# A change to a kernel

A Trainium2 kernel in Tile. Each change is traced through the code before it is run; then its result is given, and at the end why.

## The inputs

From the reference program:

~~~python
D_MODEL = 1024
BATCH = 1
SEQ = 1024
DEPTH = 1
RET_HEADS = 4
RET_DK = 256
RET_DV = 512
RET_CHUNK = 128
RET_QK_W = RET_HEADS * RET_DK
RET_V_W = RET_HEADS * RET_DV
ATT_GROUPS = ((128, 1), (512, 4), (2048, 16))
N_ATT_GROUPS = len(ATT_GROUPS)
ATT_HEADS_PER_GROUP = 4
ATT_HEAD_DIM = 128
ATT_GROUP_W = ATT_HEADS_PER_GROUP * ATT_HEAD_DIM
N_ATT_HEADS = N_ATT_GROUPS * ATT_HEADS_PER_GROUP
REL_BUCKETS = 32
REL_MAX_DIST = 2048
D_FF = 4 * D_MODEL
N_BRANCHES = 2
RMS_EPS = 1e-6
GN_EPS = 1e-5
ROPE_BASE = 10000.0
IN_SIZES = ([RET_QK_W, RET_QK_W, RET_V_W, RET_V_W]
            + [ATT_GROUP_W] * (3 * N_ATT_GROUPS)
            + [D_MODEL] * N_BRANCHES)
IN_COLS = sum(IN_SIZES)
IN_OFFSETS = [sum(IN_SIZES[:i + 1]) for i in range(len(IN_SIZES) - 1)]
kernel_name = "hybrid_retention_dilated_attn_block"
_drawn_inputs = setup_inputs
def setup_inputs(seed: int = 0) -> dict:
    key = jax.random.key(seed)
    ks = jax.random.split(key, 18)
    nrm = jax.random.normal
    f32 = jnp.float32
    return {
        "x": nrm(ks[0], (BATCH, SEQ, D_MODEL), f32),
        "c": nrm(ks[1], (BATCH, D_MODEL), f32),
        "w_ada": nrm(ks[2], (DEPTH, D_MODEL, 6 * D_MODEL), f32) * D_MODEL ** -0.5,
        "b_ada": nrm(ks[3], (DEPTH, 6 * D_MODEL), f32) * 0.02,
        "norm1_g": 1.0 + 0.02 * nrm(ks[4], (DEPTH, D_MODEL), f32),
        "w_in": nrm(ks[5], (DEPTH, D_MODEL, IN_COLS), f32) * D_MODEL ** -0.5,
        "rel_bias": nrm(ks[6], (REL_BUCKETS, N_ATT_HEADS), f32) * 0.5,
        "ret_gn_g": 1.0 + 0.02 * nrm(ks[7], (DEPTH, RET_V_W), f32),
        "ret_gn_b": 0.02 * nrm(ks[8], (DEPTH, RET_V_W), f32),
        "w_ret_out": nrm(ks[9], (DEPTH, RET_V_W, D_MODEL), f32) * RET_V_W ** -0.5,
        "w_att_out": nrm(ks[10], (DEPTH, ATT_GROUP_W, D_MODEL), f32) * ATT_GROUP_W ** -0.5,
        "w_o": nrm(ks[11], (DEPTH, D_MODEL, D_MODEL), f32) * D_MODEL ** -0.5,
        "norm2_g": 1.0 + 0.02 * nrm(ks[12], (DEPTH, D_MODEL), f32),
        "w_ff1": nrm(ks[13], (DEPTH, D_MODEL, D_FF), f32) * D_MODEL ** -0.5,
        "w_ff2": nrm(ks[14], (DEPTH, D_FF, D_MODEL), f32) * D_FF ** -0.5,
        "norm_f_g": 1.0 + 0.02 * nrm(ks[15], (D_MODEL,), f32),
    }
def setup_inputs(seed=0):
    import zlib
    import numpy as np
    out = dict(_drawn_inputs(seed))
    spreads = {}
    factors = {'norm1_g': 5.291,
     'ret_gn_g': 21.418,
     'ret_gn_b': 21.525,
     'norm2_g': 13.749,
     'norm_f_g': 21.063,
     'rel_bias': 14.762}
    for name, (base, spread) in spreads.items():
        noise = np.random.default_rng([zlib.crc32(name.encode()), seed]).standard_normal(out[name].shape)
        drawn = base * np.exp(spread * noise) if base else spread * noise
        out[name] = __import__('jax').numpy.asarray(drawn.astype(out[name].dtype))
    for name, factor in factors.items():
        out[name] = (out[name] * factor).astype(out[name].dtype)
    return out
~~~

## The kernel

This version passes the check below. Parts that the changes do not touch are left out, as marked.

~~~python
import itertools
import math
from contextlib import ExitStack
import numpy as np
import concourse.bass as bass
import concourse.tile as tile
from concourse import mybir
from concourse._compat import with_exitstack
F32 = mybir.dt.float32
F32R = mybir.dt.float32r
AF = mybir.ActivationFunctionType
ALU = mybir.AluOpType
AX = mybir.AxisListType
P = 128
D = 1024
S = 1024
NK = D // P
# ... lines 18 to 28 left out
GATES = tuple(i for i in range(16) if not any(i in c for c in COVER))
# ... lines 30 to 35 left out
CS_MH = 141
# ... lines 37 to 44 left out
class Steps:
# ... lines 46 to 50 left out
        self.marks.append(sum(len(loads) for loads, _, _ in self.steps))
    def add(self, body, loads=(), manual=False):
        self.steps.append((list(loads), body, manual))
# ... lines 54 to 107 left out
def block_kernel(ctx, tc, io, stop=None, dbg=None):
    nc = tc.nc
    ctx.enter_context(tc.manual_schedule())
    def fv(t):
        return t.bitcast(F32)
    dram = ctx.enter_context(tc.tile_pool(name="dram", bufs=1, space=bass.MemoryType.DRAM))
    cst = ctx.enter_context(tc.tile_pool(name="cst", bufs=1))
    wraw = ctx.enter_context(tc.tile_pool(name="wraw", bufs=3))
    whl = ctx.enter_context(tc.tile_pool(name="whl", bufs=3))
# ... lines 117 to 136 left out
    pad = cst.tile([P, 2 * NK], F32, name="ng2")
# ... lines 138 to 142 left out
    mhalf = ct[:, CS_MH:CS_MH + 8]
# ... lines 144 to 147 left out
        lo = whl.tile([P, 1024], F32R, tag="wl", name=raw.name + "l")
# ... lines 149 to 152 left out
    def mm3(outs, w, xs, first, last, skip=False):
# ... lines 154 to 165 left out
    class Blocks:
# ... lines 167 to 171 left out
        def prep(self, *items):
            for q, n in items:
                b11, b12 = self.raw[q, 1][:, :512], self.raw[q, 1][:, 512:]
                b21, b22 = self.raw[q, 2][:, :512], self.raw[q, 2][:, 512:]
# ... lines 176 to 191 left out
        def flush(self):
            if self.low:
                _, _, t, src = self.low
# ... lines 195 to 226 left out
        def run(self, items, sums, before=lambda q, n: None, after=lambda q, n: None, ahead=()):
            for q, n in items:
# ... lines 229 to 232 left out
                while sums and len(self.slots) > 1:
                    self.prep(sums.pop(0))
                self.flush()
                if n not in ahead:
# ... lines 237 to 252 left out
    def x4(name, dt=F32):
        return xpool.tile([P, 1024], dt, tag="x", bufs=26, name=name)
    xt = [x4(f"xt{k}") for k in range(NK)]
    rb1 = x4("rb1")
    onehot = [x4("onehot0"), x4("onehot1")]
    rows = [x4("rows"), onehot[1][:, 384:]]
    brow_d = [dram.tile([12, 384], F32, name=f"browd{g}") for g in range(3)]
    bias_d = [[dram.tile([P, 384], F32, name=f"biasd{g}_{a}") for a in range(4)] for g in range(3)]
    early = {}
    def early_load(k):
        for i in (SC1 + k, SH1 + k):
            early[i] = x4(f"em{i}")
            nc.sync.dma_start(early[i], io["w_ada"][i])
        nc.sync.dma_start(xt[k], io["xT"][k])
# ... lines 267 to 274 left out
    def rstd_of(ss, name, pool):
        nb = ss.shape[1]
        rs = pool.tile([P, 8], F32, tag="rs", bufs=2, name=name + "rs")
        nc.vector.tensor_scalar(rs[:, :nb], ss, 1.0 / D, RMS_EPS, op0=ALU.mult, op1=ALU.add)
        nc.gpsimd.tensor_tensor(rs[:, :nb], rs[:, :nb], mhalf[:, :nb], op=ALU.pow)
# ... lines 280 to 290 left out
    first = {"lows": []}
    def bias_cut(t, g):
        return t[0][:, 384 * g:384 * g + 384] if g < 2 else t[1][:, :384]
    def startup(issue, prepare, limits):
        limits = iter(limits)
        first["release"] = lambda: issue(next(limits))
        crow, orow = x4("crow")[:1], x4("orow")[:1, :P]
        nc.vector.memset(rel[32:33], 1.0)
        nc.vector.memset(orow, 1.0)
        nc.sync.dma_start(crow, io["c"])
        xn = [x4(f"xn{b}") for b in range(NC)]
        for b in range(NC):
            nc.sync.dma_start(xn[b], io["x"][b])
            if b == 1:
                nc.sync.dma_start(rel[:32], io["rel_bias"])
                for g in range(3):
                    nc.sync.dma_start(bias_cut(onehot, g)[:33], io["onehot"][:, 384 * g:384 * g + 384])
            if b == 4:
                nc.sync.dma_start(ct, io["cst"])
                nc.sync.dma_start(vec, io["vec"])
# ... lines 311 to 326 left out
        first["rb"] = [rstd_bcast(rs, 4 * j, 4, f"n1{j}") for j in range(2)]
# ... lines 328 to 332 left out
        first["lows"].pop(0)()
# ... lines 334 to 344 left out
    def mod1(k, parts=(SC1, SH1)):
        for i in parts:
            i += k
            t = early[i]
            nc.vector.scalar_tensor_tensor(t, t, 1.0, cb, op0=ALU.mult, op1=ALU.mult, accum_out=mods[:, i:i + 1])
    def mod_prep(i):
        def prep(raw):
            nc.vector.scalar_tensor_tensor(raw, raw, 1.0, cb, op0=ALU.mult, op1=ALU.mult,
# ... lines 353 to 355 left out
    def mod_load(i):
        return io["w_ada"][i], mod_prep(i)
    def h1_mods(k):
        sh = mods[:, SH1 + k:SH1 + k + 1]
        nc.vector.tensor_add(sh, sh, vec[:, VC_BADA + SH1 + k:VC_BADA + SH1 + k + 1])
        nc.vector.scalar_tensor_tensor(a1[:, k:k + 1], mods[:, SC1 + k:SC1 + k + 1], bs1[:, k:k + 1],
                                       vec[:, VC_N1 + k:VC_N1 + k + 1], op0=ALU.add, op1=ALU.mult)
    def h1_scale(k, j=None):
        ts = slice(0, S) if j is None else slice(512 * j, 512 * j + 512)
        t = xt[k][:, ts]
        nc.vector.scalar_tensor_tensor(t, t, a1[:, k:k + 1], rb1 if j is None else first["rb"][j],
                                       op0=ALU.mult, op1=ALU.mult)
        nc.scalar.activation(hh[k][:, ts], t, AF.Identity, bias=mods[:, SH1 + k:SH1 + k + 1])
    def h1_low(k):
        nc.vector.scalar_tensor_tensor(hl[k], xt[k], mods[:, SH1 + k:SH1 + k + 1], fv(hh[k]),
                                       op0=ALU.add, op1=ALU.subtract)
# ... lines 372 to 379 left out
    def at(gen, n, call):
        for i, _ in enumerate(gen):
# ... lines 382 to 384 left out
    def drain(gen):
        for _ in gen:
            pass
    def weave(main, n, fill, m, lag=0, rest=True):
        done = 0
        for i, _ in enumerate(main):
# ... lines 391 to 395 left out
    ret_ctx = ExitStack()
    R = {}
    def open_ret():
        x_ctx.close()
        R["p"] = ret_ctx.enter_context(tc.tile_pool(name="ret", bufs=1, reuse_waits="tile"))
        R["state"] = R["p"].tile([P, 2, DV], F32, name="state")
        R["sh"] = R["p"].tile([P, 2, DV], F32R, name="stateh")
        R["sl"] = R["p"].tile([P, 2, DV], F32R, name="statel")
    def etile(name, dt=F32):
        return R["p"].tile([P, 1024], dt, tag="E", bufs=12, name=name)
    y_d = dram.tile([P, 4, 8, 512], F32, name="y")
# ... lines 407 to 431 stand in the diff
        dma_sum(yt_d["t3"], b12, b22)
        dma_sum(yt_d["t2"], yt_d["t1"], b22)
        dma_sum(yt_d["t4"], yt_d["t2"], b21)
    hd = {}
    NG = H * NC
    qk_d = [dram.tile([P, 4, S], F32, name=f"qkd{h}") for h in range(H)]
    v_d = [dram.tile([P, NC, 2, DV], F32, name=f"vd{h}") for h in range(H)]
    def fetch(i):
        h, c = divmod(i, NC)
        if i > 1:
            hd["qk", i] = R["p"].tile([P, 4, C], F32, tag="qk", bufs=4, name=f"qk{h}{c}")
        elif i == 0:
            t = whl.tile([P, 1024], F32, tag="wl", name="qk01").rearrange("p (a b c) -> p a b c", a=2, b=4)
            for j in range(2):
                hd["qk", j] = t[:, j]
                nc.sync.dma_start(t[:, j], qk_d[0][:, :, j * C:(j + 1) * C])
        if i > 1:
            nc.sync.dma_start(hd["qk", i], qk_d[h][:, :, c * C:(c + 1) * C])
        if i > 0:
            v = R["p"].tile([P, 2, DV], F32R, tag="V", bufs=4, name=f"v{h}{c}")
        else:
            v = whl.tile([P, 1024], F32R, tag="wh", name="v00").rearrange("p (a b) -> p a b", a=2)
        hd["v", i] = v
        nc.sync.dma_start(fv(v), v_d[h][:, c])
    def flat(ps):
        return ps.rearrange("p a b -> p (a b)")
    def jit_qk(i):
        src = hd["qk", i]
        if i > 1:
            t = R["p"].tile([P, 2, 4, C], F32R, tag="j", bufs=2, name=f"j{i}")
        else:
            t = whl.tile([P, 1024], F32R, tag=("wh", "wl")[i], name=f"j{i}")
            t = t.rearrange("p (a b c) -> p a b c", a=2, b=4)
        nc.scalar.copy(t[:, 0], src)
        nc.gpsimd.tensor_sub(t[:, 1], src, fv(t[:, 0]))
        hd["j", i] = t
    def s_kt(i):
# ... lines 469 to 491 left out
        if pk is not None:
# ... lines 493 to 496 left out
            nc.vector.scalar_tensor_tensor(flat(kl), flat(pk), kd, fv(flat(kh)), op0=ALU.mult, op1=ALU.subtract)
# ... lines 498 to 518 left out
    def chunk(h, c, ahead, w=None):
        p = R["p"]
        g = NC * h + c
        if g + 3 < NG:
            fetch(g + 3)
# ... lines 524 to 540 left out
        for i, kv in enumerate(kvs):
            if c == 0:
                nc.vector.tensor_copy(st[:, i, :], kv)
            else:
                nc.vector.scalar_tensor_tensor(st[:, i, :], st[:, i, :], float(GAMMA[h] ** C), kv,
                                               op0=ALU.mult, op1=ALU.add)
        ahead(2)
# ... lines 548 to 559 left out
        if g + 2 < NG:
            jit_qk(g + 2)
# ... lines 562 to 570 left out
        nc.vector.tensor_scalar(gr, ba[:, 1:2], ct[:, CS_QD2 + h:CS_QD2 + h + 1], GN_EPS, op0=ALU.mult, op1=ALU.add)
        nc.gpsimd.tensor_tensor(gr, gr, mhalf[:, 0:1], op=ALU.pow)
        nc.vector.tensor_mul(gr, gr, ct[:, CS_QD + h:CS_QD + h + 1])
        on = p.tile([P, DV], F32, tag="on", bufs=1, name=f"onm{h}{c}")
        nc.vector.tensor_scalar(on, po, ba[:, 0:1], gr, op0=ALU.subtract, op1=ALU.mult)
# ... lines 576 to 583 left out
    va_d = [dram.tile([S, 512], F32, name=f"vad{g}") for g in range(3)]
    aq_d = {(p, g, a): dram.tile([P, S], F32, name=f"aqd{p}{g}{a}") for p in range(2) for g in range(3) for a in range(2)}
    h12_d = [dram.tile([P, 2, 512], F32, name=f"h12d{m}") for m in range(4)]
    av = {}
    def av_k(g, k, w):
# ... lines 589 to 602 left out
        for c in range(NC) if k == NK - 1 else ():
            if c % 2 == 0:
                t = x4(f"avo{g}{c}")
# ... lines 606 to 608 left out
    def split_first(raw):
        hi = whl.tile([P, 1024], F32R, tag="wh", name=raw.name + "h")
        lo = whl.tile([P, 1024], F32R, tag="wl", name=raw.name + "l")
        nc.scalar.copy(hi, raw)
        first["lows"].append(lambda: nc.vector.tensor_sub(lo, raw, fv(hi)))
        return hi, lo
    split_first.weight = True
    def av_first(kk):
        def body(ahead, w):
            for k in (2 * kk, 2 * kk + 1):
                if k == 0:
                    for j, rb in enumerate(first["rb"]):
                        nc.scalar.copy(rb1[:, 512 * j:512 * j + 512], rb)
                if k % 2 == 0:
                    ahead(1)
                if k + 1 < NK:
                    h1_mods(k + 1)
                    h1_scale(k + 1)
                    if first["lows"]:
                        first["lows"].pop(0)()
# ... lines 629 to 631 left out
                    elif k + 2 < NK:
# ... lines 633 to 638 left out
                if k == 3:
                    first["release"]()
# ... lines 641 to 643 left out
                if k == NK - 1:
                    ahead(1)
                    if first["lows"]:
                        first["lows"].pop(0)()
                    nc.sync.dma_start(cs, io["cossin"])
                    nc.sync.dma_start(decay, io["decay"])
        return body
    XA = {}
    for m in range(4):
        XA["11", m] = hh[2 * m][:, :512], hl[2 * m][:, :512]
        XA["21", m] = hh[2 * m + 1][:, :512], hl[2 * m + 1][:, :512]
        XA["22", m] = hh[2 * m + 1][:, 512:], hl[2 * m + 1][:, 512:]
        XA["t4", m] = hh[2 * m][:, 512:], hl[2 * m][:, 512:]
    def sums_of_h(name):
        low = None
        for m in range(4):
# ... lines 660 to 666 left out
            elif name == "t3":
                r = e1
                nc.vector.scalar_tensor_tensor(r, e1, dsh1[:, m:m + 1], o1, op0=ALU.add, op1=ALU.subtract)
            elif name == "t2":
                r = o1
                nc.vector.scalar_tensor_tensor(r, o1, sh, e0, op0=ALU.add, op1=ALU.add)
            else:
                r = o0
                nc.vector.scalar_tensor_tensor(r, o0, sh, o1, op0=ALU.add, op1=ALU.subtract)
            if name != "t4":
                t = x4(f"xa{name}{m}", F32R)
                XA[name, m] = t[:, :512], t[:, 512:]
            if low:
                nc.vector.tensor_sub(low[0], low[1], fv(low[2]))
            hi, lo = XA[name, m]
# ... lines 682 to 684 left out
    def av_step(g, kk):
        def body(w):
# ... lines 687 to 699 left out
            if (g, kk) == (2, 1):
                BA.prep((0, "11"), (0, "s1"))
            if (g, kk) == (2, 2):
                a_load(1, 1)
                a_load(1, 2)
                BA.prep((0, "s3"), (0, "s2"))
# ... lines 706 to 709 left out
    PAIRS = [{"r": r_pairs, "a": a_pairs, "g": g_pairs}[i].pop(0) for i in "rargrargrargrargaa"]
    NA = len(PAIRS)
    OA = {}
    def a_load(q, part):
        pair = PAIRS[q]
        src = io[{"g": "w_gate2", "a": "w_aq"}.get(pair[0]) or f"w_r{pair[1]}"]
        i = 2 * pair[1] + pair[2] if pair[0] == "a" else pair[-1]
        if q == 0 or q % 2 == 0 and part == 2:
            r = x4(f"wa{q}{part}")
# ... lines 719 to 722 left out
    def a_place(kind, name):
        return x4(name, F32R) if kind == "x" else whl.tile([P, 1024], F32R, tag=kind, name=name)
    def a_two(name):
        t = x4(name)
# ... lines 727 to 730 left out
    def a_out(q, n, x, y=None):
        pair = PAIRS[q]
        if q not in OA:
            OA[q] = [x4(f"qa{q}{i}") for i in range(2)]
# ... lines 735 to 739 left out
        elif pair[0] == "a" and pair[1] == 2:
# ... lines 741 to 749 left out
        if n in ("12", "21"):
            if pair[0] == "g":
                dst = gate_d[GATES[2 * pair[1] + i]]
            elif pair[0] == "a":
                dst = aq_d[pair[2], pair[1], i]
            else:
                return
            nc.sync.dma_start(dst, OA[q][i])
    def rotate(q):
        _, t, h = PAIRS[q]
        u, v = BA.t[q]
        for hf in range(2):
            hs = slice(512 * hf, 512 * hf + 512)
            x1, x2, cos, sin = OA[q][0][:, hs], OA[q][1][:, hs], cs[:, 0, hs], cs[:, 1, hs]
            for f, o, x, y in ((nc.vector.tensor_mul, u, x2, sin), (nc.vector.tensor_mul, v, x1, sin),
                               (nc.vector.tensor_mul, x1, x1, cos), (nc.vector.tensor_mul, x2, x2, cos),
                               (nc.vector.tensor_sub, x1, x1, u), (nc.vector.tensor_add, x2, x2, v)):
                f(o, x, y)
                yield
        for i in range(2):
            nc.sync.dma_start(qk_d[h][:, 2 * (t == "k") + i], OA[q][i])
    gate_d = [dram.tile([P, S], F32, name=f"gated{i}") for i in range(16)]
# ... lines 772 to 778 stand in the diff
        def before(q, n):
            if n == ORDER[0] and q + 2 < NA:
                for part in (1, 2):
# ... lines 782 to 787 stand in the diff
                while turns:
                    drain(turns.pop())
                turns.append(rotate(q))
            if q == NA - 1 and n in ("12", "s4"):
                v_load(n == "s4")
            if q == NA - 1 and n == "22":
                for j in range(2):
                    v_w(0, j)
        BA.run([(q, n) for q in range(NA) for n in ORDER], sums, before, after)
        while turns:
            drain(turns.pop())
        values(ahead)
    VPLAN = {"11": ("11", 1, "a"), "12": ("21", 1, "b"), "s1": ("t1", 1, "c"), "s2": ("t2", -1, "a"),
             "s3": ("t3", -1, "a"), "22": ("t4", -1, "a"), "s4": ("22", 1, "c")}
    VSEQ = [(hp, n) for hp in range(2) for n in VPLAN]
    V = {"post": []}
    def v_place(i, part, j):
        name = f"vw{part}{i}{j}"
        return whl.tile([P, 1024], F32R, tag="w" + part, name=name) if i % 3 == 1 and i < 13 else x4(name, F32R)
    def v_load(i):
# ... lines 808 to 814 stand in the diff
        V["w", i, j] = hi, lo
        V["low", i, j] = lo, hi, sign
    def v_low(i, j):
        lo, hi, sign = V.pop(("low", i, j))
        if sign > 0:
            nc.vector.tensor_sub(lo, fv(lo), fv(hi))
        else:
            nc.vector.scalar_tensor_tensor(lo, fv(lo), -1.0, fv(hi), op0=ALU.mult, op1=ALU.subtract)
    def v_mm(i, p):
        hp, n = VSEQ[i]
        x, _, bank = VPLAN[n]
        new = n in ("11", "12", "s1")
        if new:
            V["ps", bank, p] = ps_s(f"v{bank}{hp}{p}")
        for m in range(4):
            xh, xl = (t[:, p * P:p * P + P] for t in XA[x, m])
            wh, wl = (t[:, 512 * (m % 2):512 * (m % 2) + 512] for t in V["w", i, m // 2])
            mm3([V["ps", bank, p]], (xh, xl), [(wh, wl)], new and m == 0, m == 3, True)
    def v_post(i, p):
        hp, n = VSEQ[i]
        ps = V["ps", VPLAN[n][2], p]
        if n == "11":
            V["r", p] = x4(f"vr{hp}{p}", F32R)
        r1, r2 = (fv(V["r", p])[:, 512 * j:512 * j + 512] for j in range(2))
        if n in ("11", "s2"):
            nc.scalar.copy(r1, ps)
            return
        if n == "s1":
# ... lines 843 to 849 stand in the diff
            nc.vector.scalar_tensor_tensor(t[:, 1], ps, -1.0, fv(t[:, 0]), op0=ALU.mult, op1=ALU.subtract)
        else:
            src, dst = {"12": (r1, r1), "s3": (r2, r2), "s4": (r1, r2)}[n]
            (nc.vector.tensor_sub if n == "s3" else nc.vector.tensor_add)(dst, src, ps)
            nc.scalar.copy(t[:, 0], dst)
            nc.vector.tensor_sub(t[:, 1], dst, fv(t[:, 0]))
        blk = {"12": "11", "s4": "12", "s3": "22", "22": "21"}[n]
        nc.sync.dma_start(v_d[2 * hp + int(blk[0]) - 1][:, p + 4 * (int(blk[1]) - 1)], fv(t))
    def values(ahead):
        last = len(VSEQ) - 1
        for j in range(2):
            v_low(0, j)
        for i, (hp, n) in enumerate(VSEQ):
            if i + 2 <= last:
                v_load(i + 2)
            for p in range(4):
                v_mm(i, p)
                if V["post"]:
                    v_post(*V["post"].pop())
                V["post"].append((i, p))
                if p < 2 and i < last:
                    v_w(i + 1, p)
                    if p:
# ... lines 873 to 890 stand in the diff
            fetch(g)
        s_kt(0)
        banks(False)
    for kk in range(4):
        steps.add(av_first(kk), [(io["w_av"][kk], split_first)], manual=True)
    for g in (1, 2):
        for kk in range(4):
            steps.add(av_step(g, kk), [(io["w_av"][4 * g + kk], split_first if (g, kk) == (1, 0) else split_w)])
    steps.mark()
    steps.add(queries_keys, manual=True)
    later_mods = [G1 + k for k in range(NK)] + [SH2 + k for k in range(NK)] + \
                 [SC2 + k for k in range(NK)] + [G2 + k for k in range(NK)]
    for h in range(H):
        for c in range(NC):
            steps.add((lambda h, c: lambda ahead, *w: chunk(h, c, ahead, *w))(h, c),
                      ([wsplit(io["w_rg"][4 * h + c // 2])] if c % 2 == 0 else []) + [mod_load(later_mods[8 * h + c])],
# ... lines 907 to 910 left out
    def open_att():
        ret_ctx.close()
        r0.close()
        A["r1"] = right_ctx.enter_context(tc.tile_pool(name="right1", bufs=1, side="right", reuse_waits="tile"))
# ... lines 915 to 949 left out
    def bias_load(pair):
        bt = A["p"].tile([P, 1280], F32, tag="bias", name=f"bias{pair}")
        A["bias"] = bt
        for g in range(3):
            for a in range(2):
                src = bias_d[g][2 * pair + a]
                if g < 2:
                    dst = bt[:, 512 * g + 256 * a:512 * g + 256 * a + 256]
                    off, w = 127, 256
                else:
                    dst = bt[:, 1024 + 128 * a:1024 + 128 * a + 128]
                    off, w = 255, 128
                ap = bass.AP(tensor=src.tensor, offset=src.offset + off, ap=[[383, 128], [1, w]])
                nc.sync.dma_start(dst, ap)
# ... lines 964 to 969 left out
    def q_prep(pair, g, a):
        def prep(raw):
            hi, lo = ring(f"qh{pair}{g}{a}"), ring(f"ql{pair}{g}{a}")
            nc.scalar.mul(hi, raw, QSCALE)
            nc.vector.scalar_tensor_tensor(lo, raw, QSCALE, fv(hi), op0=ALU.mult, op1=ALU.subtract)
# ... lines 975 to 977 left out
        hi, lo = ring(f"kh{pair}{g}{a}"), ring(f"kl{pair}{g}{a}")
        src, h_, l_ = by_blocks(ps, g), shaped(hi, g), shaped(lo, g)
# ... lines 980 to 982 left out
    def scores_gen(pair, g, a):
# ... lines 984 to 987 left out
        for bank in SB[g]:
# ... lines 989 to 998 left out
            if all(x[1] == n for x in cols):
# ... lines 1000 to 1002 left out
                elif g == 1:
# ... lines 1004 to 1014 left out
    def scores_end(pair, g, a):
# ... lines 1016 to 1019 left out
        elif g == 1:
# ... lines 1021 to 1031 left out
    def v_rows(pair, g, j):
# ... lines 1033 to 1035 left out
        elif g == 1:
# ... lines 1037 to 1129 left out
    def pv_mm(g, a, bank, pt, acc, seen):
# ... lines 1131 to 1137 left out
        for i, q, k, n in runs:
# ... lines 1139 to 1142 left out
            first = bk not in seen
# ... lines 1144 to 1163 left out
    def pv(pair, *groups):
# ... lines 1165 to 1175 left out
        for item in items:
# ... lines 1177 to 1180 left out
            if len(queue) == 3:
                yield mm(*queue.pop(0))
# ... lines 1183 to 1196 left out
    def att_step(pair, i):
        g, a = combos[i]
        def body(*args):
# ... lines 1200 to 1203 left out
            if i > 0:
                last = combos[i - 1]
                weave(gen, NK, scores_gen(pair, *last), len(SB[last[0]]), lag=2)
            elif pair == 0:
                args[0](1, True)
                for _ in range(4):
# ... lines 1210 to 1222 left out
            if i > 0:
                scores_end(pair, *last)
                if last[1] == 1:
                    stats_out(pair, last[0])
        return body
    def cover_step(pair, n):
        i = COVER[pair][n]
        def body(*args):
# ... lines 1231 to 1240 left out
            elif n == 1:
                drain(at(gen, 4, lambda: v_split(pair, 0)))
            elif n == 2:
# ... lines 1244 to 1257 left out
    for pair in range(2):
        for i, (g, a) in enumerate(combos):
            steps.add(att_step(pair, i),
                      [wsplit(io["w_ak"][g * 4 + 2 * pair + a])] +
                      ([(aq_d[pair, *combos[i - 1]], q_prep(pair, *combos[i - 1]))] if i > 0 else []),
                      manual=i == pair == 0)
        for n in range(len(COVER[pair])):
            more = [(aq_d[pair, *combos[-1]], q_prep(pair, *combos[-1]))] if n == 0 else []
            steps.add(cover_step(pair, n), more + [wsplit(io["w_gate"][len(COVER[0]) * pair + n])], manual=n == 2)
# ... lines 1267 to 1285 left out
    steps.add(gate_step, [wsplit(io["w_gate"][len(COVER[0] + COVER[1])])])
    def open_mh():
        hpool_ctx.close()
        G["mh"] = mh_ctx.enter_context(tc.tile_pool(name="mh", bufs=1, reuse_waits="tile"))
        nc.vector.scalar_tensor_tensor(a2, mods[:, SC2:SC2 + NK], 1.0, vec[:, VC_N2:VC_N2 + NK],
                                       op0=ALU.add, op1=ALU.mult)
# ... lines 1292 to 1323 left out
    RPLAN = {"11": ("11", -1, "a"), "s1": ("t1", 1, "c"), "s2": ("t2", 1, "a"), "s4": ("22", 1, "c"),
             "s3": ("t3", -1, "a"), "12": ("21", 1, "b"), "22": ("t4", -1, "a")}
    RSEQ = [(n, c) for n in RPLAN for c in range(2)]
    Q = {"ps": {}, "post": [], "last": [], "todo": []}
# ... lines 1328 to 1330 left out
        src = y_d[:, YB.index(b)] if b in YB else yt_d[b]
# ... lines 1332 to 1340 left out
    def r_low(*now):
        Q["last"].append(now)
        if len(Q["last"]) > 1 or not now:
            lo, hi, sign = Q["last"].pop(0)
            if sign > 0:
                nc.vector.tensor_sub(lo, fv(lo), fv(hi))
            else:
                nc.vector.scalar_tensor_tensor(lo, fv(lo), -1.0, fv(hi), op0=ALU.mult, op1=ALU.subtract)
    def r_flush():
        while Q["last"]:
            lo, hi, sign = Q["last"].pop(0)
            if sign > 0:
                nc.vector.tensor_sub(lo, fv(lo), fv(hi))
            else:
# ... lines 1355 to 1364 stand in the diff
        if i == 0:
            return G["p"].tile([P, 1024], F32R, tag="g0", bufs=8, name=name)
        if i % 3 == 1:
            return whl.tile([P, 1024], F32R, tag="w" + part, name=name)
        return A["r1"].tile([P, 1024], F32R, tag="att", bufs=8, name=name)
    def r_w(i, s):
        lo, hi = Q["w", i, s], r_place(i, "h", s)
        nc.scalar.copy(hi, fv(lo))
        r_low(lo, hi, 1.0)
        Q["w", i, s] = hi, lo
    def r_mm(i, p):
        n, c = RSEQ[i]
        bank = RPLAN[n][2]
        new = n in ("11", "s1", "12") and c == 0
        if new and bank != "c":
            Q["ps", bank, p] = ps_s(f"ro{bank}{p}")
        hi, lo = Q["w", i, p // 2]
# ... lines 1382 to 1384 left out
    def r_post(n, p):
# ... lines 1386 to 1388 left out
        if n == "s1":
# ... lines 1390 to 1393 left out
        dst = {"11": e[:, :512], "12": e[:, :512], "s2": e[:, 512:], "s4": e[:, 512:]}.get(n)
        if n[0] == "s" and n in ("s1", "s3"):
            dst = o[:, 512:]
        if n in ("11", "s1", "s2"):
            nc.scalar.copy(dst, ps)
        else:
            (nc.vector.tensor_add if n == "12" else nc.vector.tensor_sub)(dst, dst, ps)
# ... lines 1401 to 1407 left out
    def r_final(blk, p):
# ... lines 1409 to 1411 left out
        if blk == "21":
            nc.vector.scalar_tensor_tensor(ga, Q["ps", "a", p], -1.0, ga, op0=ALU.mult, op1=ALU.mult)
# ... lines 1414 to 1429 left out
    DONE = {"s4": "12", "s3": "22", "12": "11"}
    def ret_out(ahead):
# ... lines 1432 to 1434 left out
        for i, (n, c) in enumerate(RSEQ):
# ... lines 1436 to 1442 left out
            for p in range(4):
                r_mm(i, p)
                if Q["post"]:
                    r_post(*Q["post"].pop())
# ... lines 1447 to 1450 left out
                elif p > 1 and i + 2 < len(RSEQ):
# ... lines 1452 to 1456 left out
                if i == len(RSEQ) - 1:
# ... lines 1458 to 1462 left out
                    if p == 1:
                        ahead(1)
# ... lines 1465 to 1470 left out
    for j in range(4):
        steps.add(att_out_step(j), [wsplit(io["w_att_out"][j])])
    steps.add(ret_out, manual=True)
    def x1_load(f, src=None):
        t = G["p"].tile([P, S], F32, tag="g0", bufs=8, name=f"x1{'r' if src else ''}_{f}")
        nc.sync.dma_start(t, (src or io["xT"])[f])
# ... lines 1477 to 1487 left out
    def wo_step(hf, f):
        def body(w):
# ... lines 1490 to 1510 left out
            nc.vector.scalar_tensor_tensor(x, ps, mods[:, G1 + f:G1 + f + 1], x, op0=ALU.mult, op1=ALU.add)
# ... lines 1512 to 1514 left out
    x1_d = [dram.tile([P, S], F32, name=f"x1d{f}") for f in range(8)]
    X = {}
    EARLY = {(0, 4): ((0, "11"), (1, "11")), (0, 5): ((0, "12"), (1, "12")), (0, 6): ((0, "s1"), (0, "s3")),
             (0, 7): ((1, "s1"), (1, "s3")), (1, 0): ((0, "s2"), (0, "s4")), (1, 1): ((1, "s2"), (1, "s4")),
             (1, 6): ((0, "22"),), (1, 7): ((1, "22"),)}
    def h2_first(ks):
        def low():
            k, t, lo, hi = G.pop("h2low")
            nc.vector.scalar_tensor_tensor(lo, t, mods[:, SH2 + k:SH2 + k + 1], fv(hi), op0=ALU.add, op1=ALU.subtract)
        for k in ks:
            t = G["x1", k][:, :512]
            nc.vector.scalar_tensor_tensor(t, t, a2[:, k:k + 1], G["rb"], op0=ALU.mult, op1=ALU.mult)
# ... lines 1527 to 1595 left out
    def x_split(name, m, src, pool, tag, bufs, k=None):
# ... lines 1597 to 1606 left out
        nc.scalar.activation(hi, src, AF.Identity, bias=sh)
        return lambda: nc.vector.scalar_tensor_tensor(lo, src, sh, fv(hi), op0=ALU.add, op1=ALU.subtract)
    def ff1(ahead):
# ... lines 1610 to 1663 left out
        def t4(m):
# ... lines 1665 to 1712 left out
    B = {"low": [], "ps": {}, "post": []}
# ... lines 1714 to 1741 left out
        lo = B["x", i, j]
# ... lines 1743 to 1748 left out
    def b_w(i, p):
        c, n = SEQ[i]
        b11, b12, b21, b22 = (B[c, b, p // 2][:, 512 * (p % 2):512 * (p % 2) + 512] if (c, b, p // 2) in B else None
# ... lines 1752 to 1759 left out
            nc.vector.tensor_add(src, *{"s1": (b21, b22), "s2": (src, b11), "s4": (src, b12)}[n])
        else:
            src = {"11": b11, "12": b12, "22": b22}[n]
        hi, lo = mh(f"w2h{i}{p}"), mh(f"w2l{i}{p}")
        b_split(hi, lo, src)
        B["w", i, p] = hi, lo
    def b_mm(i, p):
        c, n = SEQ[i]
        bank = PLAN[n][1]
        if n in ("11", "s1", "12"):
            B["ps", bank, p] = ps_s(f"f2{bank}{i}{p}")
        ps, (wh, wl) = B["ps", bank, p], B["w", i, p]
        for m in range(4):
            mm3([ps], (wh[:, m * P:m * P + P], wl[:, m * P:m * P + P]), [B["x", i, m // 2][m % 2]],
                m == 0 and n in ("11", "s1", "12"), m == 3, True)
    def b_post(i, p):
        _, bank, (r, t), sign = PLAN[SEQ[i][1]]
# ... lines 1777 to 1779 left out
        nc.vector.scalar_tensor_tensor(x, B["ps", bank, p], g, x, op0=ALU.mult, op1=ALU.add)
    def second_ahead(n):
# ... lines 1782 to 1787 left out
        elif n == "s1":
# ... lines 1789 to 1792 left out
        elif n == "s3":
# ... lines 1794 to 1796 left out
        elif n == "12":
            for p in range(4):
                b_w(1, p)
        elif n == "22":
            b_load(1)
    def ff2_blocks(ahead):
        for i, (c, n) in enumerate(SEQ):
# ... lines 1804 to 1809 left out
            if c + 1 < NS:
                for b in {"s3": ("11", "21"), "12": ("12",), "22": ("22",)}.get(n, ()):
                    for s in range(2):
                        b_raw(c + 1, b, s)
            if i == len(SEQ) - 2:
                first["release"]()
            for p in range(4):
# ... lines 1817 to 1821 left out
                if B["post"]:
                    b_post(*B["post"].pop())
                B["post"].append((i, p))
                if i == len(SEQ) - 1 and p == 1:
                    b_flush()
                    ahead(1)
        b_flush()
        b_post(*B["post"].pop())
# ... lines 1830 to 1836 left out
    def ff2(c, j):
        def body(w):
            xs = [halves(*M["a", 4 * c + k]) for k in range(4)]
            for f in range(2):
# ... lines 1841 to 1843 left out
                for hf in range(2):
                    x = G["x1", i][:, 512 * hf:512 * hf + 512]
                    nc.vector.scalar_tensor_tensor(x, ps[hf], mods[:, G2 + i:G2 + i + 1], x, op0=ALU.mult, op1=ALU.add)
# ... lines 1847 to 1858 left out
    def ff2_last(r, j):
        t0, n = RUNS[r]
        hs = slice(t0, t0 + n)
        def body():
            for i in (2 * j, 2 * j + 1):
# ... lines 1864 to 1868 left out
                nc.vector.scalar_tensor_tensor(x, ps, mods[:, G2 + i:G2 + i + 1], x, op0=ALU.mult, op1=ALU.add)
# ... lines 1870 to 1891 left out
    def fin_out(r, tiles):
        t0, n = RUNS[r]
        hs = slice(t0, t0 + n)
        for i in tiles:
# ... lines 1896 to 1898 left out
            nc.vector.scalar_tensor_tensor(o[:, i % 2, :], G["x1", i][:, hs], vec[:, VC_NF + i:VC_NF + i + 1],
                                           G["rb", r], op0=ALU.mult, op1=ALU.mult)
            if i % 2 == 1:
                nc.sync.dma_start(io["out"][i - 1:i + 1].rearrange("f p t -> p f t")[:, :, hs], o)
# ... lines 1903 to 1910 left out
    steps.add(ff1, manual=True)
    steps.add(ff2_blocks, manual=True)
    behind = []
    for c in range(2 * NS, 7):
        for j in range(4):
            steps.add(ff2(c, j), [wsplit(io["w_ff2"][4 * (c - 2 * NS) + j])] + behind)
            behind = [(a_d[4 * c + 4 + j], a_prep(4 * c + 4 + j))]
    for r in range(3):
        for j in range(4):
            steps.add(ff2_last(r, j), behind + [(io["w_ff2"][28 - 8 * NS + j], last_prep(j))] if r == 0 else [])
# ... lines 1921 to 1926 left out
def _cols(w):
    k, n = w.shape
    return np.ascontiguousarray(w.reshape(k // P, P, n // P, P).transpose(2, 1, 0, 3)).reshape(n // P, P, -1)
def _pairs(w):
    k, n = w.shape
    t = w.reshape(k // 256, 2, P, n // 256, 2, P).transpose(3, 4, 2, 1, 0, 5)
    return np.ascontiguousarray(t).reshape(n // P, P, -1)
def _k4(w):
    k = w.shape[0]
    t = w.reshape(k // 512, 4, P, 4, 2, P).transpose(0, 3, 2, 4, 1, 5)
    return np.ascontiguousarray(t).reshape(k // 512 * 4, P, 1024)
def _quads(w):
    k = w.shape[0]
    t = w.reshape(k // 1024, 4, 2, P, 2, 2, 2, P).transpose(0, 6, 2, 4, 3, 5, 1, 7)
# ... lines 1941 to 1950 stand in the diff
    t = w.reshape(NK // kk, kk, P, n, width).transpose(3, 0, 2, 1, 4)
    return np.ascontiguousarray(t).reshape(n * (NK // kk), P, 1024)
def _vec(v):
    return np.asarray(v).reshape(-1, P).T
def _constants():
    f = np.float32
    half = 128
    inv = (f(10000.0) ** (-np.arange(half, dtype=f) / f(half))).astype(f)
    ang = inv[:, None] * np.arange(S, dtype=f)[None, :]
    cossin = np.stack([np.cos(ang), np.sin(ang)], axis=1).astype(f)
    cst = np.zeros((P, CS_W), f)
    decay = np.zeros((P, H * C), f)
    cst[:, CS_ID:CS_ID + P] = np.eye(P, dtype=f)
    i = np.arange(C, dtype=np.float64)
    for h in range(H):
        lg = math.log(GAMMA[h])
        decay[:, h * C:(h + 1) * C] = \
            np.where(i[None, :] >= i[:, None], np.exp(-lg * (i[:, None] + 1)), 0.0) / 16.0
        cst[:, CS_KDEC + h] = np.exp(lg * (C - 1 - i)) / 16.0
        cst[:, CS_QD + h] = np.exp(lg * (i + 1))
        cst[:, CS_QD2 + h] = np.exp(2 * lg * (i + 1))
    cst[:, CS_ONE] = 1.0
    cst[:, CS_MH:CS_MH + 8] = -0.5
    def bucket(d):
        large = 16 + (np.log(np.maximum(d, 1).astype(f) / f(16)) / f(math.log(2048 / 16)) * f(16)).astype(np.int32)
        return np.where(d < 16, d, np.minimum(large, 31))
    onehot = np.zeros((33, 3, 384), f)
    y = np.arange(384)
    m = 255 - y
    for g, (win, dil) in enumerate(GROUPS):
        if g < 2:
            ok, dist = (m >= 0) & (m <= 128), np.clip(m, 0, 128) * dil
        else:
            ok, dist = (m >= 0) & (m <= 127) & (m % 2 == 0), np.clip(m, 0, 127) // 2 * dil
        onehot[bucket(dist), g, y] = 1.0
        onehot[32, g, ~ok] = NEG
    return {"cossin": cossin, "cst": cst, "decay": decay, "onehot": onehot.reshape(33, -1)}
def pack(x, c, w_ada, b_ada, norm1_g, w_in, rel_bias, ret_gn_g, ret_gn_b,
         w_ret_out, w_att_out, w_o, norm2_g, w_ff1, w_ff2, norm_f_g):
    A = np.asarray
    w = A(w_in)[0]
    att = w[:, 6144:10752].reshape(1024, 3, 3, 512)
    gates = lambda js: np.concatenate([w[:, 10752 + P * j:10752 + P * j + P] for j in js], axis=1)
    a = {
        "xT": np.ascontiguousarray(A(x)[0].T).reshape(NK, P, S),
        "c": A(c).reshape(1, D),
        "x": A(x)[0].reshape(NC, P, D),
        "w_ada": np.ascontiguousarray(A(w_ada)[0].T).reshape(48, P, D),
        "vec": np.ascontiguousarray(np.concatenate(
# ... lines 2000 to 2004 left out
        "w_rv": _vblocks(w[:, 2048:4096]),
        "w_rg": _cols(w[:, 4096:6144]),
        "w_aq": _pairs(att[:, :, 0].reshape(1024, 1536)),
        "w_ak": _cols(att[:, :, 1].reshape(1024, 1536)),
        "w_av": _vcols(att[:, :, 2].reshape(1024, 1536), 512),
        "w_gate": _cols(gates(i for c in COVER for i in c)),
        "w_gate2": _pairs(gates(GATES)),
        "w_ret_out": _blocks(A(w_ret_out)[0]),
# ... lines 2013 to 2020 left out
def kernel(**inputs):
# ... lines 2022 to 2025 left out
    arrays, io = {}, {}
    for name, a in packed.items():
        arrays[f"in_{name}_dram"] = a
        io[name] = nc.dram_tensor(f"in_{name}_dram", a.shape, mybir.dt.from_np(a.dtype), kind="ExternalInput").ap()
    io["out"] = nc.dram_tensor("out_0_dram", (NK, P, S), F32, kind="ExternalOutput").ap()
    with tile.TileContext(nc) as tc:
        block_kernel(tc, io)
    r = _run(nc, [arrays], core_ids=[0])
    out = r.results[0]["out_0_dram"].reshape(D, S)
    return np.ascontiguousarray(out.T).reshape(1, S, D)
~~~

## The check

Each version is built for the chip and then run in the instruction-level simulator with its race detector on. The run must end, and the outputs must be finite and agree with the reference within bounds. A version can fail by a data race, a semaphore race, a deadlock, NaN or inf, wrong values, a read of memory that it has not written, or a refusal by the build. The simulator fills memory that was never written with NaN and refuses most reads of bytes that still belong to an earlier tile. Tile gives a tile its slot at its first write; tiles of one tag take their slots in the order in which the code first writes them, while other ready work may be reordered; a deadlock over slots is found when the kernel is built.

## Change 1, to the kernel above

~~~diff
--- before.py
+++ after.py
@@ -407,25 +407,35 @@
     yt_d = {n: dram.tile([P, 8, 512], F32, name=f"y{n}") for n in ("t1", "t2", "t3", "t4")}
     YB = ("11", "12", "21", "22")
     WN = ("11", "12", "22", "s1", "s2", "s3", "s4")
-    wv_d = {n: dram.tile([P, 4, 1024], F32, name=f"wrv{n}") for n in WN}
-    ws_d = {n: dram.tile([P, 4, 1024], F32, name=f"wro{n}") for n in WN}
+    wv_d = {n: [dram.tile([P, 1024], F32, name=f"wrv{n}{j}") for j in range(4)] for n in WN}
+    ws_d = {n: [dram.tile([P, 1024], F32, name=f"wro{n}{j}") for j in range(4)] for n in WN}
+    WB = {"s1": 2, "s3": 2, "11": 0, "12": 1, "22": 3}
+    copies = [(d, src, n, j) for d, src in ((wv_d, "w_rv"), (ws_d, "w_ret_out"))
+              for ns in (("s1", "s3"), ("11",), ("12",), ("22",)) for j in range(4) for n in ns]
+    def copy_block():
+        if copies:
+            d, src, n, j = copies.pop(0)
+            nc.sync.dma_start(d[n][j], io[src][WB[n], j])
+            if n == "s3":
+                quarter_sums(d, io[src], j)
+    def quarter_sums(d, src, j):
+        s1, s2, s3, s4 = (d[f"s{i}"][j] for i in (1, 2, 3, 4))
+        def add(out, x):
+            nc.gpsimd.dma_start(out, x, accum_op=ALU.add, max_dma_last_dim=8192)
+        add(s1, src[3, j])
+        add(s3, src[0, j])
+        nc.gpsimd.dma_start(s2, s1)
+        add(s2, src[0, j])
+        nc.gpsimd.dma_start(s4, s2)
+        add(s4, src[1, j])
     def dma_sum(out, x, y):
         flat = lambda t: t.rearrange("p a b -> p (a b)").rearrange("p (a b) -> p a b", b=2048)
         nc.gpsimd.dma_start(flat(out), flat(x))
         nc.gpsimd.dma_start(flat(out), flat(y), accum_op=ALU.add, max_dma_last_dim=8192)
-    def weight_sums(t):
+    def gn_signs():
         for i, v in enumerate((VC_GNG, VC_GNB)):
             nc.vector.tensor_copy(gnv[i][:, :16], vec[:, v:v + 16])
             nc.vector.tensor_scalar_mul(gnv[i][:, 16:], vec[:, v:v + 16], -1.0)
-        nc.gpsimd.tensor_tensor(pad[:, NK:NK + 1], fv(t)[:, :1], mhalf[:, :1], op=ALU.mult)
-        for dst, src in ((wv_d, io["w_rv"]), (ws_d, io["w_ret_out"])):
-            b11, b12, b21, b22 = (src[i] for i in range(4))
-            dma_sum(dst["s1"], b21, b22)
-            dma_sum(dst["s3"], b21, b11)
-            dma_sum(dst["s2"], dst["s1"], b11)
-            dma_sum(dst["s4"], dst["s2"], b12)
-            for n, b in (("11", b11), ("12", b12), ("22", b22)):
-                nc.gpsimd.dma_start(dst[n], b)
     def result_sums():
         b11, b12, b21, b22 = (y_d[:, i] for i in range(4))
         dma_sum(yt_d["t1"], b11, b12)
@@ -772,7 +782,9 @@
     BA = Blocks("qa", XA, ["x"] * 4 + ["wh", "wl"] * 3, lambda kind: True, a_place, a_two, a_temps, a_out)
     def queries_keys(ahead):
         sums_of_h("t4")
-        weight_sums(XA["t4", 3][1])
+        for _ in range(4):
+            copy_block()
+        gn_signs()
         sums = [(q, n) for q in range(NA) for n in ORDER][4:]
         while len(BA.slots) > 1:
             BA.prep(sums.pop(0))
@@ -782,6 +794,8 @@
                     a_load(q + 2, part)
         turns = []
         def after(q, n):
+            if n in ("s1", "s2", "12"):
+                copy_block()
             if turns:
                 next(turns[0], None) or None
             if n == ORDER[-1] and PAIRS[q][0] == "r":
@@ -808,7 +822,7 @@
         hp, n = VSEQ[i]
         for j in range(2):
             lo = V["w", i, j] = v_place(i, "l", j)
-            nc.sync.dma_start(fv(lo), wv_d[n][:, 2 * hp + j])
+            nc.sync.dma_start(fv(lo), wv_d[n][2 * hp + j])
     def v_w(i, j):
         lo, hi, sign = V["w", i, j], v_place(i, "h", j), float(VPLAN[VSEQ[i][1]][1])
         nc.scalar.activation(hi, fv(lo), AF.Copy, scale=sign)
@@ -843,7 +857,9 @@
             nc.scalar.mul(r2, ps, -1.0)
             return
         t = V["r", p].rearrange("p (a b) -> p a b", a=2)
-        if n != "s4":
+        if n != "s4" and i > len(VSEQ) - 4:
+            t = x4(f"vo{i}{p}", F32R).rearrange("p (a b) -> p a b", a=2)
+        elif n != "s4":
             t = wraw.tile([P, 2, DV], F32R, tag="raw", name=f"vo{i}{p}")
         if n == "22":
             nc.scalar.mul(t[:, 0], ps, -1.0)
@@ -873,18 +889,18 @@
                         v_low(i + 1, 0)
                 if p == 2 and i < last:
                     v_low(i + 1, 1)
+                if i == last - 2 and p == 2:
+                    fetch(0)
+                if i == last - 2 and p == 3:
+                    first["release"]()
+                if i == last - 1 and p in (1, 2):
+                    jit_qk(p - 1)
                 if i == last - 1 and p == 3:
-                    fetch(0)
+                    ahead(2)
                 if i == last and p == 0:
                     for m in range(4):
                         nc.gpsimd.dma_start(hh[2 * m][:, 512:], h12_d[m][:, 0])
                         nc.gpsimd.dma_start(hl[2 * m][:, 512:], h12_d[m][:, 1])
-                    first["release"]()
-                if i == last and p == 1:
-                    jit_qk(0)
-                    jit_qk(1)
-                if i == last and p == 2:
-                    ahead(2)
         v_post(*V["post"].pop())
         open_ret()
         for g in (1, 2):
@@ -1355,10 +1371,9 @@
                 nc.vector.scalar_tensor_tensor(lo, fv(lo), -1.0, fv(hi), op0=ALU.mult, op1=ALU.subtract)
     def r_w_load(i):
         n, c = RSEQ[i]
-        src = ws_d[n]
         for s in range(2):
             lo = r_place(i, "l", s)
-            nc.sync.dma_start(fv(lo), src[:, 2 * c + s])
+            nc.sync.dma_start(fv(lo), ws_d[n][2 * c + s])
             Q["w", i, s] = lo
     def r_place(i, part, s):
         name = f"rw{part}{i}{s}"
@@ -1941,10 +1956,10 @@
     return np.ascontiguousarray(t).reshape(-1, P, 1024)
 def _blocks(w):
     t = _quads(w).reshape(2, 4, 2, P, 1024).transpose(1, 3, 0, 2, 4)
-    return np.ascontiguousarray(t).reshape(4, P, 4, 1024)
+    return np.ascontiguousarray(t.reshape(4, P, 4, 1024).transpose(0, 2, 1, 3))
 def _vblocks(w):
     t = w.reshape(4, 2, P, 2, 2, 512).transpose(4, 1, 2, 3, 0, 5)
-    return np.ascontiguousarray(t).reshape(4, P, 4, 1024)
+    return np.ascontiguousarray(t.reshape(4, P, 4, 1024).transpose(0, 2, 1, 3))
 def _vcols(w, width):
     n = w.shape[1] // width
     kk = 1024 // width
~~~

### Trace

1. The hunks, in order.
 - `wv_d` and `ws_d` become lists of four DRAM tiles `[P, 1024]` per name. New `copy_block`, `quarter_sums` and `gn_signs` replace `weight_sums`, and its `pad` write goes.
 - `queries_keys` calls `copy_block` four times, then `gn_signs`.
 - `after` calls `copy_block` for `n in ("s1", "s2", "12")`.
 - `v_load` indexes the list.
 - `v_post` takes `vo` from tag `x` instead of `raw` for `i > len(VSEQ) - 4`.
 - `values` moves `fetch(0)`, `release`, `jit_qk` and `ahead(2)` earlier.
 - `r_w_load` indexes the list; `_blocks` and `_vblocks` put the quarter axis before P.

2. Shapes. `t.reshape(4, P, 4, 1024).transpose(0, 2, 1, 3)` gives `(4, 4, P, 1024)`. `io[src][WB[n], j]` is therefore `[P, 1024]`, equal to the old `src[b][:, j]`. `wv_d[n][2 * hp + j]` has j-range 0..3 and matches the old column `2 * hp + j`; `ws_d[n][2 * c + s]` likewise. Whether another entry of the left-out pack lines uses `_blocks` or `_vblocks` is not visible; the two printed users are `w_rv` and `w_ret_out`. The printed `f"w_r{pair[1]}"` serves the pairs for which `rotate` tests `t == "k"`, so it names query and key weights, not `w_rv`.

3. Sums. Is each combination the same as before? `WB` gives `s1` and `s3` block 2 (b21). `add(s1, src[3, j])` makes b21 + b22; `add(s3, src[0, j])` makes b21 + b11; `s2` is s1 + b11; `s4` is s2 + b12. The old calls were exactly these, in the same order of addition. Within a j, `s1` is popped before `s3`, and `quarter_sums` runs only at `n == "s3"`, so both bases have been copied in code order.

4. Ordering of those DMAs. The Trainium skill's page on DMA says that one queue does not order a read after an earlier write and that an accumulate beside another access loses data, so semaphore waits are required. Here the sync copy writes `d[n][j]`, the gpsimd accumulate writes it again, and a third DMA reads it. All three name the same Tile DRAM tile, and Tile tracks RAW, WAR and WAW over tile accesses and emits the waits. No critical section surrounds them. The `s2 <- s1` copy waits for the accumulate into `s1`; `v_load` waits for the last writer of its tile. Each tile has its own name, as with `browd{g}` in the same `bufs=1` pool, whose three tiles also live together.

5. Accumulate form. The operands are `[P, 1024]` fp32 with 4096-byte rows, below the 2048-element CCE limit, and issue is from GpSimd as accumulation requires. There is no cast, since both sides are F32.

6. Is every copy issued before its reader? `copies` holds 2 × (8 + 4 + 4 + 4) = 40 entries. `queries_keys` pops 4 (s1/s3 for j 0 and 1). PAIRS has 18 letters, so `after` offers 3 × 18 = 54 more. The 20th entry, the last of `wv_d`, goes at the 16th call, in q = 5. The 40th goes at the 36th, in q = 11. First read of `wv_d`: `if q == NA - 1 and n in ("12", "s4")`, q = 17. First read of `ws_d` is in `r_w_load`, far later. The `if copies:` guard absorbs the 18 surplus calls. That `run` calls `after` for every item is in left-out lines, but `n == ORDER[-1]` inside `after` only makes sense that way.

7. The removed `pad` write. It made GpSimd wait for `XA["t4", 3]` before the sums. Did it protect bytes? The sums read inputs and write private DRAM tiles, none shared with `hl`. It acted as a delay only. The rest of `pad` is in left-out lines; no printed line reads column `NK`.

8. `raw` tag against the earlier `release`. VSEQ has 14 entries, so `last` = 13. Raw `vo` tiles come from names other than s4 that do not return early: i = 1, 4, 5, 8, and formerly 11 and 12. The condition `i > 10` moves i = 11 (s3) and 12 (22) to tag x. The last raw use is `v_post(8, 3)`, called in trip 9. `release` now runs at i = 11, p = 3, after every remaining raw `vo`. No later `vo` wants a raw slot held by a prefetched weight; that cycle would have deadlocked, and the x4 line closes it.

9. Tag x, 26 slots. At i = 11: `t3` takes 4 tiles, `V["r"]` 4, weights of 11, 12 and 13 up to 12, and `vo` 4, which makes 24 even with every weight counted. `t1` and `t2` had their last matmuls in trips 9 and 10, earlier on the PE. At i = 12: `t3` is released by trip 11, so r 4, weights 8 and `vo` up to 8 make 20. Each `vo` is released by its own store. For "22", `scalar.mul` and the vector op fill both halves before `fv(t)` is stored; for "s3" the copy and subtraction do.

10. Tag wh/wl, three slots each. `v_place` uses them at i = 1, 4, 7, 10; i = 13 is excluded by `i < 13`. After trip 10's matmuls both tags are idle. At i = 11, p = 2, `fetch(0)` takes wl `qk01` and wh `v00`. At i = 12, p = 1 `jit_qk(0)` takes wh and p = 2 `jit_qk(1)` takes wl. At p = 3 `ahead(2)` has one slot of each left for the first `wsplit`. The write order is that of the old code, and `jit_qk(p - 1)` gives indices 0 and 1 as before.

11. Reads of `fetch(0)`. `qk_d[0]` is filled by `rotate`, all drained before `values`. `v_d[0][:, 0]` is block "11", stored by n = "12", hp = 0, p = 0, at i = 1. It is therefore written ten trips before the read.

12. Sync queue after the earlier `release`. `v_load(13)` is issued at the start of trip 11, before it. Even if a raw load must wait for `ahead(2)`, what stands behind it is `vo` stores, and by step 9 the x slots needed up to i = 12, p = 3 do not depend on them. The number that `issue` loads is in left-out lines. The `h12_d` reload of `hh` stays at i = 13, after the "22" matmuls that read `t4`.

13. Weighing. No fault followed. The riskiest new access is the chain of copy, accumulate and read on `s1`/`s2`, closed by Tile's tracking of each private tile; next is the early `release`, closed by the `i > len(VSEQ) - 4` branch. The remaining doubt is in unseen prefetch lines. The forecast is that the version should pass.

Verdict before the run: it passes the check (chance of passing: 86 in 100).

### Result

The version passed the check. It also gave the right result on a Trainium2 chip.

## Why change 1 passed

A near version produced NaN or inf:

~~~text
NonfiniteError: wrvs12_157 has 131072 nan elements, 100%
~~~

From that version to this one:

~~~diff
--- before.py
+++ after.py
@@ -417,24 +417,24 @@
             d, src, n, j = copies.pop(0)
             nc.sync.dma_start(d[n][j], io[src][WB[n], j])
+            if n == "s3":
+                quarter_sums(d, io[src], j)
+    def quarter_sums(d, src, j):
+        s1, s2, s3, s4 = (d[f"s{i}"][j] for i in (1, 2, 3, 4))
+        def add(out, x):
+            nc.gpsimd.dma_start(out, x, accum_op=ALU.add, max_dma_last_dim=8192)
+        add(s1, src[3, j])
+        add(s3, src[0, j])
+        nc.gpsimd.dma_start(s2, s1)
+        add(s2, src[0, j])
+        nc.gpsimd.dma_start(s4, s2)
+        add(s4, src[1, j])
     def dma_sum(out, x, y):
         flat = lambda t: t.rearrange("p a b -> p (a b)").rearrange("p (a b) -> p a b", b=2048)
         nc.gpsimd.dma_start(flat(out), flat(x))
         nc.gpsimd.dma_start(flat(out), flat(y), accum_op=ALU.add, max_dma_last_dim=8192)
-    def weight_sums(t):
+    def gn_signs():
         for i, v in enumerate((VC_GNG, VC_GNB)):
             nc.vector.tensor_copy(gnv[i][:, :16], vec[:, v:v + 16])
             nc.vector.tensor_scalar_mul(gnv[i][:, 16:], vec[:, v:v + 16], -1.0)
-        nc.gpsimd.tensor_tensor(pad[:, NK:NK + 1], fv(t)[:, :1], mhalf[:, :1], op=ALU.mult)
-        def add(out, x):
-            nc.gpsimd.dma_start(out, x, accum_op=ALU.add, max_dma_last_dim=8192)
-        for d, src in ((wv_d, io["w_rv"]), (ws_d, io["w_ret_out"])):
-            for j in range(4):
-                s1, s2, s3, s4 = (d[f"s{i}"][j] for i in (1, 2, 3, 4))
-                add(s1, src[3, j])
-                add(s3, src[0, j])
-                nc.gpsimd.dma_start(s2, s1)
-                add(s2, src[0, j])
-                nc.gpsimd.dma_start(s4, s2)
-                add(s4, src[1, j])
     def result_sums():
         b11, b12, b21, b22 = (y_d[:, i] for i in range(4))
@@ -785,5 +785,5 @@
         for _ in range(4):
             copy_block()
-        weight_sums(XA["t4", 3][1])
+        gn_signs()
         sums = [(q, n) for q in range(NA) for n in ORDER][4:]
         while len(BA.slots) > 1:
~~~

The easiest place to break is an accumulating DMA meeting a tile with no base value. `add(s1, src[3, j])` reads its destination, and only `copy_block` writes block b21 there first. `queries_keys` issues four copies at the start; they cover `s1` and `s3` for j = 0 and 1. The other 36 come later through `after`.

Tile orders accesses by code order, so it can only make an accumulate wait for a copy already written in the code. The line that holds is `if n == "s3": quarter_sums(d, io[src], j)`: the `s1` copy of that j was popped just before and the `s3` copy is on the line above.

The near version shows what this prevents. There `weight_sums` looped over all four j right after those four copies, so the third trip accumulated into an unwritten tile. The message names `wrvs12`, that is `wrv{n}{j}` with n = `s1`, j = 2: the first quarter not yet copied. Its 131072 NaN elements are the whole 128 × 1024 tile. The accumulate's read-before-write is stated by the Trainium skill's DMA page, and the NaN fill by the check. Whatever bytes the unwritten tile held, the late copy, written after the accumulate in code order, would then overwrite the sum.

The trace in hindsight. The forecast was right. Steps 3 and 6 decided it: both bases precede `quarter_sums`, and all 40 copies are popped by the 36th `copy_block` call from `after`, in q = 11, before the first `v_load` at q = 17. Step 6 rested on left-out lines for the calls of `after` and for `ORDER`. Step 9's 24 of 26 slots counts only tiles in printed lines, and step 12 left the number loaded by `issue` open. The pass settles, for this build and simulator run, that these prefetch and slot doubts end in no deadlock; the run on the chip gave the right result.

To carry over. When a bulk copy feeding accumulating DMAs is split and spread over later steps, check for every tile that its base copy stands before its first accumulate in code order, since Tile cannot order a read after a write that is only issued later.
